# A change to a kernel

A Trainium2 kernel in raw Bass. Each change is traced through the code before it is run; then its result is given, and at the end why.

## The inputs

From the reference program:

~~~python
D_MODEL = 1024
BATCH = 1
SEQ = 256
DEPTH = 2
CHUNK = 64
N_MIXERS = 2
LRU_WIDTH = D_MODEL
LRU_BLOCKS = 8
LRU_BLOCK = LRU_WIDTH // LRU_BLOCKS
CONV_WIDTH = 4
LRU_C = 8.0
FOX_HEADS = 16
FOX_HEAD_DIM = D_MODEL // FOX_HEADS
Q_BLOCK = 2 * CHUNK
D_FF = 7 * D_MODEL // 2
N_EXPERTS = 8
TOP_K = 2
RMS_EPS = 1e-6
N_LRU = (DEPTH + 1) // 2
N_FOX = DEPTH // 2
N_DENSE = (DEPTH + 1) // 2
N_MOE = DEPTH // 2
kernel_name = "hybrid_rglru_fox_moe_trunk"
_drawn_inputs = setup_inputs
def setup_inputs(seed: int = 0) -> dict:
    key = jax.random.key(seed)
    ks = jax.random.split(key, 24)
    f32 = jnp.float32
    nrm = lambda k, shape, s: jax.random.normal(k, shape, f32) * s
    D = D_MODEL
    u = jax.random.uniform(ks[8], (N_LRU, LRU_WIDTH), f32, minval=0.9, maxval=0.999)
    a0 = u ** (1.0 / LRU_C)
    log_lambda = jnp.log(a0) - jnp.log1p(-a0)
    return {
        "x": nrm(ks[0], (BATCH, SEQ, D), 1.0),
        "norm_mix": 1.0 + nrm(ks[1], (DEPTH, D), 0.01),
        "norm_ffn": 1.0 + nrm(ks[2], (DEPTH, D), 0.01),
        "lru_w_in": nrm(ks[3], (N_LRU, D, 2 * LRU_WIDTH), D ** -0.5),
        "lru_conv_w": nrm(ks[4], (N_LRU, CONV_WIDTH, LRU_WIDTH), CONV_WIDTH ** -0.5),
        "lru_conv_b": nrm(ks[5], (N_LRU, LRU_WIDTH), 0.01),
        "lru_w_a": nrm(ks[6], (N_LRU, LRU_BLOCKS, LRU_BLOCK, LRU_BLOCK), LRU_BLOCK ** -0.5),
        "lru_b_a": nrm(ks[7], (N_LRU, LRU_WIDTH), 0.01),
        "lru_w_x": nrm(ks[9], (N_LRU, LRU_BLOCKS, LRU_BLOCK, LRU_BLOCK), LRU_BLOCK ** -0.5),
        "lru_b_x": nrm(ks[10], (N_LRU, LRU_WIDTH), 0.01),
        "lru_log_lambda": log_lambda,
        "lru_w_out": nrm(ks[11], (N_LRU, LRU_WIDTH, D), LRU_WIDTH ** -0.5),
        "fox_w_in": nrm(ks[12], (N_FOX, D, 4 * D + FOX_HEADS), D ** -0.5),
        "fox_b_f": jax.random.uniform(ks[13], (N_FOX, FOX_HEADS), f32, minval=1.0, maxval=6.0),
        "fox_q_gain": 1.0 + nrm(ks[14], (N_FOX, FOX_HEAD_DIM), 0.01),
        "fox_k_gain": 1.0 + nrm(ks[15], (N_FOX, FOX_HEAD_DIM), 0.01),
        "fox_w_out": nrm(ks[16], (N_FOX, D, D), D ** -0.5),
        "ffn_w_gate": nrm(ks[17], (N_DENSE, D, D_FF), D ** -0.5),
        "ffn_w_up": nrm(ks[18], (N_DENSE, D, D_FF), D ** -0.5),
        "ffn_w_down": nrm(ks[19], (N_DENSE, D_FF, D), D_FF ** -0.5),
        "moe_router": nrm(ks[20], (N_MOE, D, N_EXPERTS), D ** -0.5),
        "moe_w_gate": nrm(ks[21], (N_MOE, N_EXPERTS, D, D_FF), D ** -0.5),
        "moe_w_up": nrm(ks[22], (N_MOE, N_EXPERTS, D, D_FF), D ** -0.5),
        "moe_w_down": nrm(ks[23], (N_MOE, N_EXPERTS, D_FF, D), D_FF ** -0.5),
    }
def setup_inputs(seed=0):
    import zlib
    import numpy as np
    out = dict(_drawn_inputs(seed))
    spreads = {}
    factors = {'lru_b_a': 8.0, 'lru_b_x': 4.031, 'fox_q_gain': 4.012, 'fox_k_gain': 4.042}
    for name, (base, spread) in spreads.items():
        noise = np.random.default_rng([zlib.crc32(name.encode()), seed]).standard_normal(out[name].shape)
        drawn = base * np.exp(spread * noise) if base else spread * noise
        out[name] = __import__('jax').numpy.asarray(drawn.astype(out[name].dtype))
    for name, factor in factors.items():
        out[name] = (out[name] * factor).astype(out[name].dtype)
    return out
~~~

## The kernel

This version passes the check below. Parts that the changes do not touch are left out, as marked.

~~~python
from contextlib import ExitStack
import concourse.bass as bass
from concourse import mybir
P = 128
D = 1024
KT = D // P
T = 256
TT = T // P
F = 3584
CW = 512
UK = 4
FC = F // CW
H = 16
HD = D // H
E = 8
# ... lines 16 to 20 left out
HR = 4
LR = 3
RR = 6
# ... lines 24 to 27 left out
N_FOXOUT = N_FOX + 16
N_MOE = N_FOXOUT + 4
F32 = mybir.dt.float32
F32R = mybir.dt.float32r
I32 = mybir.dt.int32
ALU = mybir.AluOpType
ACT = mybir.ActivationFunctionType
AX_X = mybir.AxisListType.X
def base(c):
    return 0 if c == 0 else 4 + 6 * (c - 1)
def down(c):
    return base(c + 1) + 4 if c < FC - 1 else FFN_UNITS - 2
SLOTS = 32
STRIPS = P // SLOTS
STRIP = F // STRIPS
GROUPS = (3, 2)
ALL = sum(GROUPS)
HELD = [n * SLOTS for n in GROUPS]
FIRST_SLOT = (0, HELD[0])
PIECES = ((0, 0, CW), (1, CW, STRIP - CW))
QUARTER = D // STRIPS
ROWS = F // P
# ... lines 50 to 57 stand in the diff
LARGE, SMALL, EARLIER = range(3)
EARLY = 4
FIRST = 1
def at(count, per, i):
# ... lines 62 to 78 stand in the diff
        self.before = len(OPENING_UNITS) + (ahead - 1) * PAIR_UNITS if ahead else 0
        self.place = {unit: n for n, unit in enumerate(units)}
    def units(self, n):
        return at(N_MOE + self.before + n, PAIR_UNITS, self.i)
    def through(self, kind, job, n):
        return self.units(self.place[kind, job, n] + 1)
    def nth(self, n, per=1):
# ... lines 86 to 102 stand in the diff
    turn, of = (place - RR, LR) if place < RR + LR else (place - RR - LR, HR)
    return max(n for n in range(N_MOE) if n % of == turn)
OPENING, SECOND = Group(None, 0, OPENING_UNITS), Group(None, 1)
BOTH = E // 2
ROUNDS = 3
LOOPS, LOOPS_MAX = BOTH - 3, ROUNDS * BOTH - 3
NC = ROUNDS * E
def hybrid_trunk(nc, x, norm_mix, norm_ffn, lru_w_in, lru_conv_w, lru_conv_b, lru_w_a, lru_b_a, lru_w_x, lru_b_x,
                 lru_log_lambda, lru_w_out, fox_w_in, fox_b_f, fox_q_gain, fox_k_gain, fox_w_out, ffn_w_gate,
                 ffn_w_up, ffn_w_down, moe_router, moe_w_gate, moe_w_up, moe_w_down, out):
    with ExitStack() as ctx:
        def sem(name):
            return ctx.enter_context(nc.semaphore(name))
        def sb(name, shape, dt=F32, where=None):
            return (where or ctx).enter_context(nc.sbuf_tensor(name, shape, dt))
        ps = ctx.enter_context(nc.psum_tensor("ps", [P, 8, CW], F32))
        with ExitStack() as w3:
            xg = sb("xg", [P, KT, sum(HELD)], where=w3)
            sb("xg_gap", [P, (RR + LR + HR) * UK * CW - KT * sum(HELD) - (RING - 1) * PLACE], where=w3)
            ring = sb("ring", [P, RING - 1, PLACE], where=w3)
# ... lines 123 to 131 left out
        with ExitStack() as l3:
            aTS = sb("aTS", [P, ROWS, HELD[SMALL]], where=l3)
            ST = sb("ST", [P, ALL, T], where=l3)
# ... lines 135 to 171 left out
        ids = sb("ids", [P, NC + 1], I32)
        nblk_i = ids[:, NC:NC + 1]
# ... lines 174 to 196 left out
        with ExitStack() as a4:
# ... lines 198 to 201 left out
            aTL = sb("aTL", [P, ROWS, HELD[LARGE]], where=a4)
            yL = sb("yL", [P, GROUPS[LARGE] * QUARTER], where=a4)
            yS = sb("yS", [P, GROUPS[SMALL] * QUARTER], where=a4)
            sb("y_gap", [P, P], where=a4)
            with ExitStack() as g4:
                ring_a = sb("ring_a", [P, PLACE], where=g4)
            gtL = sb("gtL", [P, GROUPS[LARGE], STRIP], where=a4)
            gtS = sb("gtS", [P, GROUPS[SMALL], STRIP], where=a4)
# ... lines 210 to 226 left out
        places = [ring[:, n] for n in range(RING - 1)] + [ring_last[:], ring_a[:], ring_b[:], ring_c[:]]
        gts, aTs, ys = (gtL, gtS), (aTL, aTS), (yL, yS)
        def strip(c):
            return slice(c * SLOTS, (c + 1) * SLOTS)
        def held(g):
            return slice(g * SLOTS, (g + 1) * SLOTS)
        def quarter(n):
            return slice(n * QUARTER, (n + 1) * QUARTER)
# ... lines 235 to 242 left out
        landed = [sem(f"landed{i}") for i in range(RR)]
        hi_done = sem("hi_done")
        lo_done = sem("lo_done")
        used = sem("used")
        x_in, par_in, wax_in, small_in, gb_in = (sem(s) for s in ("x_in", "par_in", "wax_in", "small_in", "gb_in"))
        consts, pow_done, gx_done = sem("consts"), sem("pow_done"), sem("gx_done")
        par_T, xn_T, gate_r, gate_i, f_mm, f_cum, f_T, qk_T, scored, probs_T, pv_done, o_T, routed, slotted = (
            sem(s) for s in ("par_T", "xn_T", "gate_r", "gate_i", "f_mm", "f_cum", "f_T", "qk_T", "scored",
                             "probs_T", "pv_done", "o_T", "routed", "slotted"))
        sumsq, h_hi, lam_exp, small_hi, xp_in, gelu, sig_r, sig_i, a_exp, th_done, mult_done, z_hi = (
            sem(s) for s in ("sumsq", "h_hi", "lam_exp", "small_hi", "xp_in", "gelu", "sig_r", "sig_i", "a_exp",
                             "th_done", "mult_done", "z_hi"))
        f_silu, f_ahi, squared, f_exp, fT_hi_done, qk_done, v_done, g_sig, exped, pT_done, o_hi, w_exp, hn_hi_done = (
            sem(s) for s in ("f_silu", "f_ahi", "squared", "f_exp", "fT_hi_done", "qk_done", "v_done", "g_sig",
                             "exped", "pT_done", "o_hi", "w_exp", "hn_hi_done"))
        chain, par_done, ms_done, xn_done, h_lo, conv_done, lam_neg, lam_done, small_lo, m2_done, z_done, z_lo = (
            sem(s) for s in ("chain", "par_done", "ms_done", "xn_done", "h_lo", "conv_done", "lam_neg", "lam_done",
                             "small_lo", "m2_done", "z_done", "z_lo"))
        x_done, f_act, f_alo, f_neg, f_log, f_negF, fT_lo_done, ssq_done, qn_done, nmax = (
            sem(s) for s in ("x_done", "f_act", "f_alo", "f_neg", "f_log", "f_negF", "fT_lo_done", "ssq_done",
                             "qn_done", "nmax"))
        o_done, o_lo, hn_done, hn_lo_done, picked, w_diff, listed, counted, edges, qkg_done, const_r = (
            sem(s) for s in ("o_done", "o_lo", "hn_done", "hn_lo_done", "picked", "w_diff", "listed", "counted",
                             "edges", "qkg_done", "const_r"))
        m_part, m_gat, m_scat, m_TS = (sem(s) for s in ("m_part", "m_gat", "m_scat", "m_TS"))
# ... lines 268 to 274 stand in the diff
            return w[rows * P:(rows + UK) * P, col * CW:(col + 1) * CW].rearrange("(k p) n -> p k n", p=P)
        def swiglu_units(gate, up, dn):
            def d(c):
                return [(dn, c * UK, j) for j in range(2)]
            for c in range(FC):
                if c:
                    yield from [(gate, 0, c), (gate, UK, c), (up, 0, c), (up, UK, c)]
                else:
                    yield from [(gate, 0, c), (up, 0, c), (gate, UK, c), (up, UK, c)]
                if c:
                    yield from d(c - 1)
            yield from d(FC - 1)
        def front_units():
            for col in (2, 3, 0, 1):
                for rows in (0, UK):
                    yield lru_w_in[0], rows, col
            for rows in (0, UK):
                for col in (0, 1):
                    yield lru_w_out[0], rows, col
            yield from swiglu_units(ffn_w_gate[0], ffn_w_up[0], ffn_w_down[0])
            for col in (0, 1, 2, 3, 4, 6, 5, 7):
                for rows in (0, UK):
                    yield fox_w_in[0], rows, col
            for rows in (0, UK):
                for col in (0, 1):
                    yield fox_w_out[0], rows, col
# ... lines 301 to 309 left out
        def _(sp):
            for t in range(TT):
                sp.dma_start(X[:, t], x[0, t * P:(t + 1) * P, :]).then_inc(x_in, 16)
            for load in par_loads[4:]:
                sp.dma_start(*load).then_inc(par_in2, 16)
            for n, (w, rows, col) in enumerate(front_units()):
                if n == RR:
                    sp.wait_ge(used, 1)
                elif n > RR:
                    sp.wait_ge(lo_done, max(m for m in range(n) if DENSE[m] == DENSE[n]))
                sp.dma_start(raw[:, DENSE[n]].rearrange("p (k n) -> p k n", k=UK), unit_of(w, rows, col)
                             ).then_inc(landed[DENSE[n]], 16)
                if n == 4:
                    sp.dma_start(wax[:, 0], lru_w_a[0].rearrange("h i j -> i h j")).then_inc(wax_in, 16)
                    sp.dma_start(wax[:, 1], lru_w_x[0].rearrange("h i j -> i h j")).then_inc(wax_in, 16)
            def load(group, i, expert):
                kind, job, n = group.table[i]
                dst = places[group.slot(i)]
                if kind == "D":
                    src = expert_w[2][expert].rearrange("o (p r) n -> p (o r n)", r=ROWS)[:, n * PLACE:(n + 1) * PLACE]
                else:
                    src = expert_w["GU".index(kind)][expert, n * P:(n + 1) * P, :].rearrange("o p n -> p (o n)")
                sp.dma_start(dst, src).then_inc(arrived[group.slot(i)], 16)
# ... lines 333 to 339 stand in the diff
                            sp.wait_ge(listed, 1)
                        col = group.col(-1) + 1 if job == EARLIER else group.col() + job
                        experts[job] = bass.ds(sp.value_load(ids[0:1, bass.ds(col, 1)], min_val=0, max_val=E - 1), 1)
                    sp.wait_ge(used, group.free(i))
                    load(group, i, experts[job])
            def dense_done(*places):
                for place in places:
                    n = last_dense(place)
                    if place < RR:
# ... lines 349 to 378 stand in the diff
            loops = sp.value_load(nblk_i[0:1, 0:1], min_val=LOOPS, max_val=LOOPS_MAX)
            with sp.Fori(0, loops) as n:
                pair_loads(Group(n, 2))
            pair_loads(Group(loops, 2))
            pair_loads(Group(loops, 3, LAST_UNITS))
            for n in range(4):
                j, t = n // 2, n % 2
                sp.wait_ge(m_fin, n + 1)
                sp.dma_start(out[0, t * P:(t + 1) * P, j * CW:(j + 1) * CW], X[:, t, j * CW:(j + 1) * CW]
                             ).then_inc(out_done, 16)
            sp.wait_ge(out_done, 64)
        @block.gpsimd
        def _(pool):
            pool.memset(ident[:], 0.0).then_inc(consts, 1)
            pool.memset(upper[:], 1.0).then_inc(consts, 1)
            pool.memset(mask[:], 0.0).then_inc(consts, 1)
            pool.memset(ones[:], 1.0).then_inc(consts, 1)
            pool.memset(mhalf[:], -0.5).then_inc(consts, 1)
            pool.iota(iota[:], [[1, P]], base=1, channel_multiplier=0,
# ... lines 398 to 432 left out
        def _(act):
            nxt = [1]
            def hi_to(n):
                while nxt[0] <= min(n, N_MOE - 1):
# ... lines 437 to 456 left out
            for load in par_loads[0:4]:
                act.dma_start(*load).then_inc(par_in, 16)
# ... lines 459 to 641 left out
            hi_to(N_FOXOUT + 2)
            gate_sigmoid(1)
            hi_to(N_FOXOUT + 3)
            outputs_T_hi(2, 3)
            transposed_hi(3, LEFT)
            stream_squares(3, 0)
            transposed_hi(3, RIGHT)
            stream_squares(3, 1)
            act.wait_ge(pow_done, 12)
            act.wait_ge(hn_done, 2)
            for t in range(TT):
                nc.scalar.activation(hn_hi[:, t], xn[:, t], ACT.Copy, scale=rstd[:, 6 + t:7 + t]
                                     ).then_inc(hn_hi_done, 1)
            def gathered(group, half):
                bank = 6 if group is OPENING and half else 4
                act.wait_ge(m_gat, group.nth(half + 1, 2))
                nc.scalar.activation(xg[:, half * UK:(half + 1) * UK],
                                     ps[:, bank:bank + 2].rearrange("p b (k c) -> p (b k) c", k=2)[:, :, 0:sum(HELD)],
                                     ACT.Copy).then_inc(m_x, 1)
# ... lines 661 to 667 stand in the diff
            def y_copy(job, done):
                act.wait_ge(used, done)
                n = GROUPS[job] * QUARTER
                nc.scalar.activation(ys[job][:], flat(6, n), ACT.Copy).then_inc(m_y, 1)
            def selection_copy(group, job):
                act.wait_ge(m_TS, group.nth(job + 1, 2))
                first, n = (0, GROUPS[LARGE])[job], GROUPS[job]
                nc.scalar.activation(ST[:, first:first + n].rearrange("p a t -> p (a t)"), flat(4, n * T), ACT.Copy
# ... lines 676 to 685 stand in the diff
                    gathered(following, 1)
                y_copy(LARGE, group.through("D", LARGE, PARTS - 1))
            act.wait_ge(w_diff, 1)
            nc.scalar.activation(tv[:, 3], tv[:, 2], ACT.Exp).then_inc(w_exp, 1)
            gathered(OPENING, 0)
            gathered(OPENING, 1)
            pair(OPENING, SECOND)
            pair(SECOND, Group(0, 2))
            act.wait_ge(counted, 1)
            loops = act.value_load(nblk_i[0:1, 0:1], min_val=LOOPS, max_val=LOOPS_MAX)
            with act.Fori(0, loops) as n:
                pair(Group(n, 2), Group(n, 3))
            pair(Group(loops, 2), None)
            end = Group(loops, 3, LAST_UNITS)
            y_copy(SMALL, end.units(len(LAST_UNITS)))
        @block.tensor
        def _(pe):
            mm = nc.tensor.matmul
            def tokens_unit(m, b, src, k0, tiles, dst, first, last, steps=range(UK), between=None):
                pe.wait_ge(lo_done, at(m, FFN_UNITS, b))
                for k in steps:
                    for t in range(tiles):
# ... lines 708 to 711 left out
                        if between is not None:
# ... lines 713 to 790 left out
            def z_unit(i, steps=range(UK)):
                tokens_unit(N_IN + i, None, of_hT, UK * (i // 2), TT, lambda t: ps[:, 2 * (i % 2) + t],
                            i // 2 == 0, i // 2 == 1, steps)
# ... lines 794 to 811 left out
            def ffn_down(c, j, steps=range(UK)):
                tokens_unit(N_FFN + down(c) + j, None,
                            lambda k, t: (fT_hi[:, c % 2, k, t * P:(t + 1) * P],
                                          fT_lo[:, c % 2, k, t * P:(t + 1) * P]),
                            0, TT, lambda t: ps[:, 4 + 2 * j + t], c == 0, c == FC - 1, steps)
# ... lines 817 to 885 left out
            def scores(i, *parts):
                s, p = i // 2, i % 2
                rows = slice(p * HD, (p + 1) * HD)
                for qt in range(TT):
                    for part in range(1 + qt):
# ... lines 891 to 902 left out
                        for n, j in enumerate(js):
                            c = 4 * s + j
                            dst = ps[:, bank, n * w:(n + 1) * w]
                            qs = slice(qt * P, (qt + 1) * P)
# ... lines 907 to 918 left out
            def values(*rounds):
                for r in rounds:
# ... lines 921 to 923 left out
                    for a in range(4):
# ... lines 925 to 927 left out
                        vs = slice(h * HD, (h + 1) * HD)
# ... lines 929 to 932 left out
            def fox_unit(n, *steps):
                tokens_unit(N_FOX + 10 + n, None, of_hT, UK * (n % 2), TT, lambda t: ps[:, 6 + t], n % 2 == 0,
                            n % 2 == 1, steps or range(UK))
            def gated(t, k):
                return sg[k // UK][:, t, (k % UK) * P:(k % UK + 1) * P]
            def out_unit(n, *steps):
                pe.wait_ge(o_lo, 2 * (n // 2) + 2)
                tokens_unit(N_FOXOUT + n, None,
                            lambda k, t: (oT_hi[:, k, t * P:(t + 1) * P], oT_lo[:, k, t * P:(t + 1) * P]),
                            UK * (n // 2), TT, lambda t: ps[:, X_BANKS[n % 2] + t], n // 2 == 0, n // 2 == 1,
                            steps or range(UK))
# ... lines 944 to 1034 left out
            keep_busy(6)
            router(RIGHT).then_inc(routed, 1)
            keep_busy(16)
            pe.wait_ge(picked, 1)
            sel = tk[:, 9]
            mm(ps[:, 7, 64:64 + E], ones[:], sel[:, 0], start=True, stop=False, skip_group_check=True)
            mm(ps[:, 7, 64:64 + E], ones[:], sel[:, 1], start=False, stop=True,
               skip_group_check=True).then_inc(slotted, 1)
            mm(ps[:, 6, 32:32 + E], upper[:], sel[:, 0], start=True, stop=True, skip_group_check=True)
            mm(ps[:, 6, 40:40 + E], ones[:], sel[:, 0], start=False, stop=False, skip_group_check=True)
            mm(ps[:, 6, 40:40 + E], upper[:], sel[:, 1], start=False, stop=True,
               skip_group_check=True).then_inc(slotted, 1)
            keep_busy(20)
            def gather_part(half, bank, h, first, last):
                for k in range(half * UK, (half + 1) * UK):
                    for t in range(TT):
                        ins = mm(ps[:, bank + k % UK // 2, k % 2 * T:(k % 2 + 1) * T], h[:, t, k * P:(k + 1) * P], S[:, t],
                                 start=first and k % 2 == 0 and t == 0, stop=last and t == 1, skip_group_check=True)
                return ins
            def gather(group, half):
# ... lines 1055 to 1065 stand in the diff
                w = places[group.slot(i)]
                pe.wait_ge(arrived[group.slot(i)], group.landed(i))
                for a in range(GROUPS[job]):
                    if n == 0:
                        acc_free(group, kind, job, a)
                    x = xg[:, n, FIRST_SLOT[job] + a * SLOTS:FIRST_SLOT[job] + (a + 1) * SLOTS]
                    for b, first, width in PIECES:
                        for c in range(STRIPS):
                            ins = mm(ps[strip(c), 2 * a + b, 0:width], x, w[:, c * STRIP + first:c * STRIP + first + width],
                                     start=n == 0, stop=n == KT - 1, skip_group_check=True)
                    if n == KT - 1 and a < GROUPS[job] - 1:
                        ins.then_inc(m_part, 1)
                ins.then_inc(used, 1)
            def lowered(group, job, n):
                i, small = group.place["D", job, n], min(job, SMALL)
                pe.wait_ge(arrived[group.slot(i)], group.landed(i))
                at_place = n * PLACE
                for r in range(at_place // D, (at_place + PLACE) // D):
                    for a in range(GROUPS[small]):
                        for c in range(STRIPS):
# ... lines 1086 to 1088 left out
                            ins = mm(ps[strip(c), 6 + a // 2, quarter(a % 2)], aTs[small][:, r, held(a)],
# ... lines 1090 to 1095 left out
            def lowered_earlier(group, steps):
                for n in steps:
                    if n == 0:
                        pe.wait_ge(m_aT, group.nth(0, ALL))
                        pe.wait_ge(m_y, group.nth(-1, 2))
                    lowered(group, EARLIER, n)
            def scatter_group(g, t, dst, first):
                job = int(g >= GROUPS[LARGE])
                a = g - GROUPS[LARGE] * job
                for c in range(STRIPS):
                    ins = mm(dst(t, c), ST[strip(c), g, t * P:(t + 1) * P], ys[job][strip(c), quarter(a)],
                             start=first(t, c) and g == 0, stop=g == ALL - 1, skip_group_check=True)
                return ins
            def scatter(group):
                pe.wait_ge(m_y, group.nth(0, 2))
                pe.wait_ge(m_ST, group.nth(0, 2))
                pe.wait_ge(m_act, group.nth(3, ALL))
                for t in range(TT):
                    for g in range(ALL):
                        ins = scatter_group(g, t, lambda t, c: ps[:, 4 + c, quarter(t)], lambda t, c: t == 0)
                ins.then_inc(m_scat, 1)
            def selection_transposes(group, job):
                for a in range(GROUPS[job]):
                    g = a + GROUPS[LARGE] * job
                    for t in range(TT):
                        for c in range(STRIPS):
# ... lines 1122 to 1160 stand in the diff
                        if n == EARLY:
                            pe.wait_ge(m_ST, group.nth(2, 2))
                            pe.wait_ge(m_S, following.nth(1))
# ... lines 1164 to 1169 stand in the diff
            gather_part(1, 6, hn_hi, True, False)
# ... lines 1171 to 1177 stand in the diff
            with pe.Fori(0, loops) as n:
                pair(Group(n, 2), Group(n, 3))
            last, end = Group(loops, 2), Group(loops, 3, LAST_UNITS)
            pair(last, None)
            def last_scatter(g, t):
                return scatter_group(g, t, lambda t, c: ps[:, LAST_BANKS[t][c][0], quarter(LAST_BANKS[t][c][1])],
                                     lambda t, c: (t, c) != (1, 2))
            lowered_earlier(end, range(2))
            pe.wait_ge(m_ST, last.nth(2, 2))
            for t in range(TT):
                for g in range(GROUPS[LARGE]):
                    last_scatter(g, t)
            lowered_earlier(end, range(2, PARTS))
            pe.wait_ge(m_y, end.nth(0, 2))
            for t in range(TT):
                for g in range(GROUPS[LARGE], ALL):
                    ins = last_scatter(g, t)
                ins.then_inc(m_scat, 1)
        @block.vector
        def _(dve):
# ... lines 1198 to 1207 left out
            def lo_to(n):
                while nxt[0] <= min(n, N_MOE - 1):
# ... lines 1210 to 1278 left out
            for ch in range(2):
                lo_to(2 * ch + 3)
                cs = range(4 * ch, 4 * ch + 4)
                for w in range(CONV):
                    for c in cs:
# ... lines 1284 to 1294 left out
                        elif c == cs[-1]:
                            link(ins)
            lo_to(6)
            def z_to_lo(g):
                cs = slice(4 * g, 4 * g + 4)
# ... lines 1300 to 1315 left out
            for g in range(2):
                cs = slice(4 * g, 4 * g + 4)
# ... lines 1318 to 1379 left out
            for cc in range(5):
# ... lines 1381 to 1383 left out
                if cc < 4:
# ... lines 1385 to 1388 left out
                    for t in range(TT):
                        heads = slice(8 * t, 8 * t + 8)
# ... lines 1391 to 1410 left out
                elif cc < 4:
# ... lines 1412 to 1478 left out
            def gained(j):
                cols = slice(j * CW, (j + 1) * CW)
# ... lines 1481 to 1496 left out
            nc.vector.tensor_scalar(rank[:, 0, FIRST:FIRST + 1], rank[:, 0, FIRST:FIRST + 1], float(2 * E * T), None,
# ... lines 1498 to 1504 left out
            dve.wait_ge(routed, 1)
# ... lines 1506 to 1547 left out
            by_rank(slice(4, 5))
            nc.vector.tensor_copy(in_pairs(ids[:, 0:E]), by_size(ranked[:, 4])).then_inc(listed, 1)
# ... lines 1550 to 1552 left out
            by_rank(slice(0, 2))
# ... lines 1554 to 1570 left out
            def expert_weights():
# ... lines 1572 to 1578 left out
                by_rank(slice(2, 4))
# ... lines 1580 to 1584 left out
                ins.then_inc(m_Sw, 1)
            def expert_lists():
                for n in range(ROUNDS):
                    at_n = slice(n * E, (n + 1) * E)
# ... lines 1589 to 1595 left out
                    if n:
                        nc.vector.tensor_copy(in_pairs(ids[:, at_n]), by_size(ranked[:, 4]))
                counts = vals[:, 5]
                nc.vector.tensor_scalar(srt[:, 0], counts, float(HELD[LARGE]) + 0.5, None, ALU.is_gt)
                nc.vector.tensor_scalar(order[:, 0], counts, float(2 * HELD[LARGE]) + 0.5, None, ALU.is_gt)
                link(nc.vector.tensor_scalar(srt[:, 1], counts, float(HELD[SMALL]) + 0.5, None, ALU.is_gt))
                link(nc.vector.tensor_scalar(srt[:, 1, FIRST:FIRST + 1], counts[:, FIRST:FIRST + 1], 0.0, 1.0, ALU.mult,
# ... lines 1603 to 1611 left out
                link(nc.vector.tensor_tensor(cnt[:, 0:1], cnt[:, 0:1], cnt[:, 3:4], ALU.max))
                nc.vector.tensor_scalar(nblk_i[:], cnt[:, 0:1], float(LOOPS), None, ALU.add).then_inc(counted, 1)
            def one_hot(group, following):
                dve.wait_ge(m_TS, group.nth(2, 2))
                nc.vector.tensor_copy(cols[:], tab[:, :, bass.ds(following.col(), 2)]).then_inc(m_col, 1)
                dve.wait_ge(m_col, group.nth(1))
                for out, done in ((S, m_S), (Sw, m_Sw)):
                    for t in range(TT):
                        for job in range(2):
                            weight = (None, ALU.is_equal) if out is S else (cols[:, TT + t, job:job + 1], ALU.is_equal, ALU.mult)
                            ins = nc.vector.tensor_scalar(out[:, t, FIRST_SLOT[job]:FIRST_SLOT[job] + HELD[job]],
                                                          iota[:, 0:HELD[job]], cols[:, t, job:job + 1], *weight)
                    ins.then_inc(done, 1)
            def accumulate(group):
                dve.wait_ge(m_scat, group.nth(0))
                if group is not SECOND:
                    dve.wait_ge(m_acc, group.nth(-1))
                x = X[:].rearrange("p t (c n) -> p t c n", n=QUARTER)
                nc.vector.tensor_tensor(x, ps[:, 4:8].rearrange("p c (t n) -> p t c n", n=QUARTER), x, ALU.add
                                        ).then_inc(m_acc, 1)
# ... lines 1632 to 1638 stand in the diff
                    nc.vector.tensor_tensor(gts[job][:, a], gts[job][:, a], of_group(a), ALU.mult).then_inc(m_act, 1)
                for a in range(GROUPS[job]):
                    dve.wait_ge(m_act, group.nth((1, 4)[job] + a, ALL))
                    nc.vector.transpose(aTs[job][:, :, held(a)], gts[job][:, a].rearrange("p (q r) -> p r q", r=ROWS)
                                        ).then_inc(m_aT, 1)
            def pair(group, following):
                if group is OPENING:
                    expert_weights()
                    expert_lists()
# ... lines 1648 to 1656 stand in the diff
            loops = dve.value_load(nblk_i[0:1, 0:1], min_val=LOOPS, max_val=LOOPS_MAX)
            with dve.Fori(0, loops) as n:
                pair(Group(n, 2), Group(n, 3))
            last = Group(loops, 2)
            pair(last, None)
            dve.wait_ge(m_acc, last.nth(0))
            for j in range(2):
                for t in range(TT):
                    dve.wait_ge(m_scat, last.nth(2 if j or t else 1))
                    for banks in ([LAST_BANKS[t][2 * j:2 * j + 2]] if (j, t) != (1, 1) else
                                  [LAST_BANKS[t][c:c + 1] for c in (2, 3)]):
                        bank, side = banks[0]
                        c = LAST_BANKS[t].index(banks[0])
                        x = X[:, t, c * QUARTER:(c + len(banks)) * QUARTER].rearrange("p (c n) -> p c n", n=QUARTER)
                        ins = nc.vector.tensor_tensor(x, ps[:, bank:bank + len(banks), quarter(side)], x, ALU.add)
                    ins.then_inc(m_fin, 1)
_INS = ['x', 'norm_mix', 'norm_ffn', 'lru_w_in', 'lru_conv_w', 'lru_conv_b', 'lru_w_a', 'lru_b_a', 'lru_w_x',
        'lru_b_x', 'lru_log_lambda', 'lru_w_out', 'fox_w_in', 'fox_b_f', 'fox_q_gain', 'fox_k_gain', 'fox_w_out',
        'ffn_w_gate', 'ffn_w_up', 'ffn_w_down', 'moe_router', 'moe_w_gate', 'moe_w_up', 'moe_w_down']
_OUTS = [((1, T, D), 'float32')]
def kernel(**inputs):
# ... lines 1678 to 1683 left out
    for name in _INS:
        a = _np.ascontiguousarray(inputs[name])
        arrays[f"in_{name}_dram"] = a
        args.append(nc.dram_tensor(f"in_{name}_dram", a.shape, _mybir.dt.from_np(a.dtype), kind="ExternalInput").ap())
    for i, (shape, dtype) in enumerate(_OUTS):
        dt = _mybir.dt.from_np(_np.dtype(dtype))
        args.append(nc.dram_tensor(f"out_{i}_dram", shape, dt, kind="ExternalOutput").ap())
# ... lines 1691 to 1693 left out
~~~

## The check

Each version is built for the chip and then run in the instruction-level simulator with its race detector on. The run must end, and the outputs must be finite and agree with the reference within bounds. A version can fail by a data race, a semaphore race, a deadlock, NaN or inf, wrong values, a read of memory that it has not written, or a refusal by the build. The simulator fills memory that was never written with NaN and refuses most reads of bytes that still belong to an earlier tile. The race detector takes semaphore waits and drains, with what follows from them, as order. Queue order serves between TensorE's matmuls and transposes, except in the row-tile case below; on another engine it does not order a compute instruction's write after an earlier compute instruction's read, whatever the distance. It also counts as data races, when nothing orders them, two engines on one PSUM bank and 32-partition quadrant, reads included; two matmuls from different row tiles of one tiling mode into one bank and quadrant; and two Pool instructions in which different Q7 cores both read or both write the same 16 partitions, the cores being counted from each operand's start partition. A wait on an engine's compute instruction covers its earlier compute instructions. Most reads of SBUF or PSUM bytes last written under another tensor's name are refused, padding included.

## Change 1, to the kernel above

~~~diff
--- before.py
+++ after.py
@@ -50,8 +50,7 @@
 PLACE = F
 RING = 8
 PERMANENT = (1, 2, 0, 6, 3, 4, 5, 7)
-BESIDE_A, BESIDE_B, BESIDE_C = RING, RING + 1, RING + 2
-OPENED = (1, 2, BESIDE_B, 0, BESIDE_A, 6, 3, 4, 5, 7, BESIDE_C)
+BESIDE = (RING + 1, RING, RING + 2)
 LATE = 70
 DENSE = [n % RR if n < LATE else n % 2 for n in range(N_MOE)]
 PARTS = D * ROWS // PLACE
@@ -62,17 +61,17 @@
     return count if i is None else i * per + count
 def downs(job, steps):
     return [("D", job, n) for n in steps]
-def pair_units(opening):
-    def sums(kind, job):
-        return [(kind, job, n) for n in range(KT)]
-    early, late = (range(EARLY), range(EARLY, PARTS))
-    return (sums("G", LARGE) + ([] if opening else downs(EARLIER, early)) + sums("U", LARGE)
-            + ([] if opening else downs(EARLIER, late)) + sums("G", SMALL) + downs(LARGE, early)
-            + sums("U", SMALL) + downs(LARGE, range(EARLY, PARTS)))
-OPENING_UNITS, UNITS = pair_units(True), pair_units(False)
+def sums(kind, job):
+    return [(kind, job, n) for n in range(KT)]
+OPENING_UNITS = sums("G", LARGE) + sums("G", SMALL) + sums("U", LARGE) + sums("U", SMALL) + downs(LARGE, range(PARTS))
+UNITS = (sums("G", LARGE) + downs(EARLIER, range(EARLY)) + sums("U", LARGE) + downs(EARLIER, range(EARLY, PARTS))
+         + sums("G", SMALL) + downs(LARGE, range(EARLY)) + sums("U", SMALL) + downs(LARGE, range(EARLY, PARTS)))
 LAST_UNITS = downs(EARLIER, range(PARTS))
 PAIR_UNITS = len(UNITS)
-assert PAIR_UNITS % RING == 0 and len(OPENED) == RING + 3
+ONCE = [OPENING_UNITS.index(("U", LARGE, n)) for n in range(len(BESIDE))]
+RINGED = [i for i in range(len(OPENING_UNITS)) if i not in ONCE]
+AHEAD = set(RINGED[0:RING] + ONCE)
+assert PAIR_UNITS % RING == 0 and KT == RING
 class Group:
     def __init__(self, i, ahead, units=UNITS):
         self.i, self.ahead, self.table = i, ahead, units
@@ -86,17 +85,20 @@
         return at(per * self.ahead + n, per, self.i)
     def col(self, later=0):
         return at(2 * (self.ahead + later), 2, self.i)
-    def later(self, i):
-        return self.before + i - len(OPENED)
+    def turn(self, i):
+        if self.ahead:
+            return self.before + i - len(ONCE)
+        return RINGED.index(i)
     def slot(self, i):
-        n = self.later(i)
-        return OPENED[n] if n < 0 else PERMANENT[n % RING]
+        if not self.ahead and i in ONCE:
+            return BESIDE[ONCE.index(i)]
+        return PERMANENT[self.turn(i) % RING]
     def landed(self, i):
-        n = self.later(i)
-        return 16 if n < 0 else at(16 * (n // RING + 2), 16 * PAIR_UNITS // RING, self.i)
+        if not self.ahead and i in ONCE:
+            return 16
+        return at(16 * (self.turn(i) // RING + 1), 16 * PAIR_UNITS // RING, self.i)
     def free(self, i):
-        n = self.later(i)
-        return N_MOE + OPENED.index(PERMANENT[n]) + 1 if n < RING else self.units(i - RING + 1)
+        return self.units(i - RING + 1 if self.ahead else RINGED[self.turn(i) - RING] + 1)
 def last_dense(place):
     if place < RR:
         return max(n for n in range(N_MOE) if DENSE[n] == place)
@@ -268,7 +270,7 @@
         m_silu, m_y, m_ST, m_x = (sem(s) for s in ("m_silu", "m_y", "m_ST", "m_x"))
         m_act, m_aT, m_acc, m_S, m_Sw, m_col, m_tab, m_fin = (
             sem(s) for s in ("m_act", "m_aT", "m_acc", "m_S", "m_Sw", "m_col", "m_tab", "m_fin"))
-        arrived = [sem(f"arrived{i}") for i in range(len(OPENED))]
+        arrived = [sem(f"arrived{i}") for i in range(RING + len(BESIDE))]
         out_done, sumsq_v, par_in2, ff_T = sem("out_done"), sem("sumsq_v"), sem("par_in2"), sem("ff_T")
         h_f_done, xn_act = sem("h_f_done"), sem("xn_act")
         def unit_of(w, rows, col):
@@ -333,7 +335,7 @@
             def pair_loads(group):
                 experts = {LARGE: slice(FIRST, FIRST + 1)} if group is OPENING else {}
                 for i, (kind, job, n) in enumerate(group.table):
-                    if group is OPENING and i < len(OPENED):
+                    if group is OPENING and i in AHEAD:
                         continue
                     if job not in experts:
                         if group is OPENING:
@@ -349,30 +351,30 @@
                         sp.wait_ge(lo_done, n)
                     else:
                         sp.wait_ge(used, n + 1)
-            def open_unit(i):
-                load(OPENING, i, slice(FIRST, FIRST + 1))
+            def open_unit(kind, n):
+                load(OPENING, OPENING.place[kind, LARGE, n], slice(FIRST, FIRST + 1))
             dense_done(2, 3, 4, 5)
-            open_unit(0)
-            open_unit(1)
+            open_unit("G", 0)
+            open_unit("G", 1)
             sp.wait_ge(scored, 8)
-            open_unit(2)
+            open_unit("U", 0)
             dense_done(0, 1, 2)
-            open_unit(3)
+            open_unit("G", 2)
             sp.wait_ge(o_T, 4)
-            open_unit(4)
+            open_unit("U", 1)
             dense_done(11, 12)
-            open_unit(5)
+            open_unit("G", 3)
             dense_done(6, 7)
-            open_unit(6)
+            open_unit("G", 4)
             dense_done(7, 8, 9)
-            open_unit(7)
+            open_unit("G", 5)
             dense_done(9, 10, 11)
-            open_unit(8)
+            open_unit("G", 6)
             sp.wait_ge(routed, 1)
-            open_unit(9)
+            open_unit("G", 7)
             sp.wait_ge(hn_hi_done, 2)
             sp.wait_ge(hn_lo_done, 2)
-            open_unit(10)
+            open_unit("U", 2)
             pair_loads(OPENING)
             pair_loads(SECOND)
             sp.wait_ge(counted, 1)
@@ -661,7 +663,7 @@
             def silus(group, job):
                 for a in range(GROUPS[job]):
                     if a < GROUPS[job] - 1:
-                        act.wait_ge(m_part, group.nth((1, 5)[job] + a, 6))
+                        act.wait_ge(m_part, group.nth((1, 3 if group is OPENING else 5)[job] + a, 6))
                     else:
                         act.wait_ge(used, group.through("G", job, KT - 1))
                     nc.scalar.activation(gts[job][:, a], of_group(a), ACT.Silu).then_inc(m_silu, 1)
@@ -676,10 +678,13 @@
                                      ).then_inc(m_ST, 1)
             def pair(group, following):
                 silus(group, LARGE)
-                if group is not OPENING:
+                if group is OPENING:
+                    silus(group, SMALL)
+                else:
                     y_copy(SMALL, group.through("D", EARLIER, PARTS - 1))
                 selection_copy(group, LARGE)
-                silus(group, SMALL)
+                if group is not OPENING:
+                    silus(group, SMALL)
                 selection_copy(group, SMALL)
                 if following is not None:
                     gathered(following, 0)
@@ -1055,11 +1060,16 @@
                 gather_part(half, 4, hn_hi, True, False)
                 gather_part(half, 4, hn_lo, False, True).then_inc(m_gat, 1)
             def acc_free(group, kind, job, a):
-                if kind == "U":
+                if group is OPENING:
+                    if job == SMALL:
+                        pe.wait_ge(m_silu if kind == "G" else m_act, 1 + a)
+                    elif kind == "U":
+                        pe.wait_ge(m_silu, 4 + a if a < GROUPS[SMALL] else 1 + a)
+                elif kind == "U":
                     pe.wait_ge(m_silu, group.nth((1, 4)[job] + a, ALL))
                 elif job == SMALL:
                     pe.wait_ge(m_act, group.nth(1 + a, ALL))
-                elif group is not OPENING and a < GROUPS[SMALL]:
+                elif a < GROUPS[SMALL]:
                     pe.wait_ge(m_act, group.nth(a - 1, ALL))
             def summed(group, kind, job, n):
                 i = group.place[kind, job, n]
@@ -1122,39 +1132,15 @@
                             ins = mm(ps[strip(c), 4 + a // 2, a % 2 * T + t * P:a % 2 * T + (t + 1) * P], Sw[:, t, held(g)],
                                      ident[:], start=a % 2 == 0 and t == 0, stop=True, skip_group_check=True)
                 ins.then_inc(m_TS, 1)
-            def pair(group, following):
-                for n in range(KT):
-                    if group is OPENING:
-                        if n % UK == 0:
-                            pe.wait_ge(m_x, 1 + n // UK)
-                    elif n == 0:
-                        pe.wait_ge(m_x, group.nth(2, 2))
-                    summed(group, "G", LARGE, n)
-                if group is not OPENING:
-                    lowered_earlier(group, range(EARLY))
-                for n in range(KT):
-                    summed(group, "U", LARGE, n)
-                if group is not OPENING:
-                    lowered_earlier(group, range(EARLY, PARTS))
-                for n in range(KT):
-                    summed(group, "G", SMALL, n)
-                    if n == 1 and group is not OPENING:
-                        scatter(group)
-                    if n == 4:
-                        pe.wait_ge(m_Sw, group.nth(1))
-                        if group is OPENING:
-                            pe.wait_ge(m_act, group.nth(3, ALL))
-                        else:
-                            pe.wait_ge(m_acc, group.nth(0))
-                        selection_transposes(group, LARGE)
-                pe.wait_ge(m_aT, group.nth(GROUPS[LARGE], ALL))
-                for n in range(EARLY):
+            def lowered_large(group, steps):
+                for n in steps:
+                    if n == 0:
+                        pe.wait_ge(m_aT, group.nth(GROUPS[LARGE], ALL))
                     lowered(group, LARGE, n)
                     if n == 1:
                         pe.wait_ge(m_ST, group.nth(1, 2))
                         selection_transposes(group, SMALL)
-                for n in range(KT):
-                    summed(group, "U", SMALL, n)
+            def lowered_with_gather(group, following):
                 for n in range(EARLY, PARTS):
                     lowered(group, LARGE, n)
                     if following is not None and n < EARLY + 2:
@@ -1164,6 +1150,44 @@
                         else:
                             pe.wait_ge(m_x, following.nth(1, 2))
                         gather(following, n - EARLY)
+            def opening_pair():
+                for n in range(KT):
+                    if n % UK == 0:
+                        pe.wait_ge(m_x, 1 + n // UK)
+                    summed(OPENING, "G", LARGE, n)
+                for n in range(KT):
+                    summed(OPENING, "G", SMALL, n)
+                for n in range(KT):
+                    summed(OPENING, "U", LARGE, n)
+                for n in range(KT):
+                    summed(OPENING, "U", SMALL, n)
+                    if n == 4:
+                        pe.wait_ge(m_Sw, 1)
+                        pe.wait_ge(m_act, 3)
+                        selection_transposes(OPENING, LARGE)
+                lowered_large(OPENING, range(EARLY))
+                lowered_with_gather(OPENING, SECOND)
+            def pair(group, following):
+                for n in range(KT):
+                    if n == 0:
+                        pe.wait_ge(m_x, group.nth(2, 2))
+                    summed(group, "G", LARGE, n)
+                lowered_earlier(group, range(EARLY))
+                for n in range(KT):
+                    summed(group, "U", LARGE, n)
+                lowered_earlier(group, range(EARLY, PARTS))
+                for n in range(KT):
+                    summed(group, "G", SMALL, n)
+                    if n == 1:
+                        scatter(group)
+                    if n == 4:
+                        pe.wait_ge(m_Sw, group.nth(1))
+                        pe.wait_ge(m_acc, group.nth(0))
+                        selection_transposes(group, LARGE)
+                lowered_large(group, range(EARLY))
+                for n in range(KT):
+                    summed(group, "U", SMALL, n)
+                lowered_with_gather(group, following)
             pe.wait_ge(m_S, 1)
             pe.wait_ge(hn_hi_done, 2)
             gather_part(0, 4, hn_hi, True, False)
@@ -1171,7 +1195,7 @@
             pe.wait_ge(hn_lo_done, 2)
             gather_part(0, 4, hn_lo, False, True).then_inc(m_gat, 1)
             gather_part(1, 6, hn_lo, False, True).then_inc(m_gat, 1)
-            pair(OPENING, SECOND)
+            opening_pair()
             pair(SECOND, Group(0, 2))
             pe.wait_ge(counted, 1)
             loops = pe.value_load(nblk_i[0:1, 0:1], min_val=LOOPS, max_val=LOOPS_MAX)
@@ -1632,7 +1656,7 @@
             def products(group, job):
                 for a in range(GROUPS[job]):
                     if a < GROUPS[job] - 1:
-                        dve.wait_ge(m_part, group.nth((3, 6)[job] + a, 6))
+                        dve.wait_ge(m_part, group.nth((4 if group is OPENING else 3, 6)[job] + a, 6))
                     else:
                         dve.wait_ge(used, group.through("U", job, KT - 1))
                     dve.wait_ge(m_silu, group.nth((1, 4)[job] + a, ALL))
@@ -1648,9 +1672,12 @@
                 products(group, LARGE)
                 if group is not OPENING:
                     accumulate(group)
+                if group is OPENING:
+                    products(group, SMALL)
                 if following is not None:
                     one_hot(group, following)
-                products(group, SMALL)
+                if group is not OPENING:
+                    products(group, SMALL)
             pair(OPENING, SECOND)
             pair(SECOND, Group(0, 2))
             dve.wait_ge(counted, 1)
~~~

### Trace

1. Inventory, in diff order.
- Constants: `OPENED` gives way to `BESIDE = (9, 8, 10)`. These index `places`, so they are `ring_b`, `ring_a`, `ring_c`.
- Unit tables: the opening order becomes G-large, G-small, U-large, U-small, D-large. `ONCE`, `RINGED` and `AHEAD` are new.
- `Group`: `turn`, `slot`, `landed` and `free` are rewritten.
- `arrived`: still 11 semaphores.
- SP: the skip test becomes `i in AHEAD`, and `open_unit` takes kind and n.
- ACT: `silus` uses a new `m_part` number, and `silus(OPENING, SMALL)` moves ahead of `selection_copy`. Touches `gtL`, `gtS`, banks 0-5.
- PE: new `acc_free` branches, and `opening_pair` is split from `pair`. Touches banks 0-7 and, among other semaphores, `m_silu`, `m_act`, `m_x`, `m_Sw`, `m_ST`.
- DVE: `products` uses a new `m_part` number, and `products(OPENING, SMALL)` moves before `one_hot`.

2. Unit numbering. `PARTS` = 1024·28/3584 = 8. `OPENING_UNITS` has 40 entries: G-large 0-7, G-small 8-15, U-large 16-23, U-small 24-31, D-large 32-39. `UNITS` has 48, and 48 % 8 = 0. `ONCE` = [16, 17, 18] and `RINGED` has 37 entries. So U-large 0 goes to place 9, U-large 1 to place 8, and U-large 2 to place 10. G-large 0-7 go to 1, 2, 0, 6, 3, 4, 5, 7.

3. Do the opening loads land in places already free of dense data? By place, the old sequence was 1, 2, 9, 0, 8, 6, 3, 4, 5, 7, 10. The new calls G0, G1, U0, G2, U1, G3 to G7, U2 give the same places after the same waits, for example `sp.wait_ge(o_T, 4)` before place 8. The start of each load is unchanged.

4. Ring reuse. Unit 8 has turn 8, place 1, `landed` 32, and waits `units(RINGED[0] + 1)`, that is G0 consumed. Unit 19 has turn 16, place 1, `landed` 48, and waits for unit 8. Unit 39 has turn 36, place 3, and waits for `RINGED[28]` = 31. SECOND unit 0 has turn 37 = 40 - 3, place 4, and waits N_MOE + 40 - 7, which is opening unit 32, itself turn 29 and place 4. The ring arithmetic holds, with `arrived` counting 16 per turn.

5. Lifetimes of the three side places, which change most. The printed allocation is `with ExitStack() as g4: ring_a = sb("ring_a", [P, PLACE], where=g4)`, followed by `gtL = sb("gtL", [P, GROUPS[LARGE], STRIP], where=a4)` and `gtS`. `g4` closes before `gtL` is made, so `gtL` starts where `ring_a` did. `STRIP` = 896. `gtL` takes 3·896·4 = 10752 bytes and `gtS` 2·896·4 = 7168; `ring_a` is 14336 bytes. `gtL` covers its first 10752 bytes and `gtS` the remaining 3584. The definitions of `ring_b` and `ring_c` lie in left-out lines and are not judged.

6. Before the change, place 8 was opening unit 4, G-large 4. PE waited for its arrival and consumed it before `used` reached the end of G-large. Some silus start after `m_part` 1 or 2, raised in G-large n = 7, so those also follow that unit. The overlap with `gtL` was therefore safe.

7. Now place 8 holds unit 17, U-large 1. PE first waits for `arrived[8]` at `pe.wait_ge(arrived[group.slot(i)], group.landed(i))` in `summed(OPENING, "U", LARGE, 1)`. What does ACT wait for before writing `gtL`? Silu a = 0 waits `m_part` 1, a = 1 waits `m_part` 2, and a = 2 waits `used` through G-large 7. Those PE increments follow waits on the arrivals of units 0-7 only, at places 0-7.

8. Is the DMA into `ring_a` ordered before those ACT writes in some other way? SP issues it after `o_T` 4 and then issues more loads on the same queue, and ACT transitively sees those later arrivals. The Trainium skill's DMA page says completion is not FIFO per issuing engine, and that a later DMA's full count says nothing about an earlier one's data. Only `arrived[8]` reports this one, and no printed wait on it precedes the silus. The DMA write of `ring_a` and the ScalarE write of `gtL[:, 0]` touch the same bytes with nothing ordering them.

9. Does U-large at least read `ring_a` before the overwrite? The new `acc_free` has `pe.wait_ge(m_silu, 4 + a if a < GROUPS[SMALL] else 1 + a)`. U-large n = 0, a = 0 waits `m_silu` 4, so all three large silus and the first small one are finished before unit 16 even starts. Unit 17 then reads weights from bytes holding silu outputs, last written under `gtL` and `gtS`. That second fault is certain wherever execution continues, and it would be refused as a read of another tensor's bytes.

10. PSUM order. `m_part` in the opening: G-large gives 1, 2; G-small 3; U-large 4, 5; U-small 6. `silus` waits 1, 2 and 3, and `products` waits 4, 5 and 6. G-small group a reuses banks 2a and 2a+1 after `m_silu` 1 + a. U-large a = 0, 1 wait `m_silu` 4, 5 and a = 2 waits 3. U-small a waits `m_act` 1 + a. Accumulators are emptied before reuse.

11. Selection transposes in `opening_pair` write from bank 4 after `m_act` 3, when large group 2 has left banks 4 and 5; U-small uses only banks 0-3. D-large writes from bank 6 after `m_aT` 3.

12. Deadlock? `products(OPENING, SMALL)` needs U-small, which needs `m_act` 1 and 2 from the large products, already issued. `one_hot` waits `m_TS` 2, from the small transposes after D-large 1 and `m_ST` 1, which ACT gives after both silus. No cycle appears among the printed waits.

13. Ranking. The schedule counts are consistent. The lifetime of place 8 is broken in two ways: the DMA write against the ACT write, unordered and met at the first opening silu, and the later PE read of overwritten bytes. The race is met earlier, so a data race is the leading forecast. The refused read would come first only if the load's completion counted as ordered by later loads.

Verdict before the run: it fails with a data race (chance of passing: 3 in 100).

### Result

The version read memory that it had not written, or went out of bounds.

~~~text
RuntimeError: Attempt to read data for sbuf tensor ring_a (id: 76) accessed memory that's potentially conflicting with
  - gtL (line 119, 
~~~

## Trying a fix

Step 9 found this: the cut message names `ring_a` as read and `gtL` as conflicting, the overlap step 5 sized at 10752 bytes. A repair can give place 8 a unit consumed before the opening silus, without loading the small expert before `listed` or upsetting 37 ring turns.

~~~diff
--- before.py
+++ after.py
@@ -69,6 +69,8 @@
 LAST_UNITS = downs(EARLIER, range(PARTS))
 PAIR_UNITS = len(UNITS)
-ONCE = [OPENING_UNITS.index(("U", LARGE, n)) for n in range(len(BESIDE))]
+ONCE = [OPENING_UNITS.index((kind, LARGE, n)) for kind, n in (("U", 0), ("G", 3), ("U", 2))]
 RINGED = [i for i in range(len(OPENING_UNITS)) if i not in ONCE]
+RINGED.insert(RING - 1, RINGED.pop(RINGED.index(OPENING_UNITS.index(("U", LARGE, 1)))))
+RINGED.insert(2 * RING, RINGED.pop(2 * RING - 1))
 AHEAD = set(RINGED[0:RING] + ONCE)
 assert PAIR_UNITS % RING == 0 and KT == RING
@@ -362,15 +364,15 @@
             open_unit("G", 2)
             sp.wait_ge(o_T, 4)
+            open_unit("G", 3)
+            dense_done(11, 12)
+            open_unit("G", 4)
+            dense_done(6, 7)
+            open_unit("G", 5)
+            dense_done(7, 8, 9)
+            open_unit("G", 6)
+            dense_done(9, 10, 11)
+            open_unit("G", 7)
+            sp.wait_ge(routed, 1)
             open_unit("U", 1)
-            dense_done(11, 12)
-            open_unit("G", 3)
-            dense_done(6, 7)
-            open_unit("G", 4)
-            dense_done(7, 8, 9)
-            open_unit("G", 5)
-            dense_done(9, 10, 11)
-            open_unit("G", 6)
-            sp.wait_ge(routed, 1)
-            open_unit("G", 7)
             sp.wait_ge(hn_hi_done, 2)
             sp.wait_ge(hn_lo_done, 2)
~~~

Place 8 now holds G-large 3, whose arrival and read precede every `m_part`, closing the race and the refused read. U-large 1 takes place 7 at turn 7. Turn 15 goes to U-large 3 and turn 16 to G-small 7, so no G-small load waits on U-large 1. The last eight turns stay unchanged for `SECOND`. U-large 0 already read `ring_b` cleanly after the silus; the left-out position of `ring_c` against `gtS` is the main risk. Chance of passing: 83 in 100.

The patched version passed the check.

The run passes: a cure, with place 8 read before any opening silu. It shows no refusal for `ring_c`, whose position was left open. The eleven early loads stay, but U-large 3 now waits for U-large 1 instead of G-small 0, so SP holds it and the loads queued behind it until PE has read U-large 1. No part was tried alone, and the patched version was not run on a chip.

## Why change 1 failed

The rule is in the check: most reads of bytes last written under another tensor's name are refused, and PE's read of these weights was. A unit placed in `ring_a` has to be consumed before the first write of `gtL` or `gtS`. Before the change G-large 4 stood there, and every opening silu waits for the end of a sum over all of G-large. On a chip, silu outputs would serve as weights (not run).

The trace in hindsight. Steps 5 to 7 and 9 reached the cause; step 8 overstated a rule and step 13 ranked the faults wrongly. Step 13 said "The race is met earlier" after step 9 had called the refused read certain.

No printed line waits on `arrived[8]` before the silus, but step 8 went too far in saying that a later DMA's full count says nothing about an earlier one's data. The DMA page of the Trainium skill says that of a later DMA on one engine; it also says that each increment lands after every earlier write from its own SDMA engine. These loads span 128 partitions, so by that page each runs on all 16 engines, and PE waits for the full counts of G-large 3 to 7, issued after U-large 1, before any silu is released. The write pair was therefore not shown to be unordered, and neither was the race that the try speaks of closing.

The failing run reports the read; whether the detector would flag the write pair is not shown. The printed `acc_free` line makes the read follow the overwrite on every schedule that gets so far, so it deserved the forecast.

In the patched version PE waits on `arrived[8]` in G-large 3, ahead of every opening silu, so neither question arises there. The ring numbers of steps 2 and 4 recount correctly for the failing version.

To carry over. When prefetched units are reassigned to buffers that share bytes with a later tensor, check that each unit is consumed before that tensor's first write to the unit's bytes. Where a read after the overwrite is forced by a wait, rank it above a pair of writes whose lack of order is in doubt.
